# A change to a kernel

A Trainium2 kernel in Tile. Each change is traced through the code before it is run; then its result is given, and at the end why.

## The inputs

From the reference program:

~~~python
D_MODEL = 1024
BATCH = 1
SEQ = 1024
DEPTH = 1
FOX_HEADS = 8
FOX_HEAD_DIM = 64
FOX_WIDTH = FOX_HEADS * FOX_HEAD_DIM
Q_BLOCK = 128
GLA_HEADS = 4
GLA_KEY_DIM = 64
GLA_VAL_DIM = 128
GLA_K_WIDTH = GLA_HEADS * GLA_KEY_DIM
GLA_V_WIDTH = GLA_HEADS * GLA_VAL_DIM
GLA_GATE_RANK = 16
GLA_TAU = 16.0
GLA_CHUNK = 64
POOL_WINDOWS = (2, 4, 8, 16)
POOL_GROUPS = len(POOL_WINDOWS)
POOL_GROUP_DIM = 128
POOL_WIDTH = POOL_GROUPS * POOL_GROUP_DIM
N_BRANCHES = 3
RMS_EPS = 1e-6
IN_SPLITS = (FOX_WIDTH, FOX_WIDTH, FOX_WIDTH, FOX_HEADS,
             GLA_K_WIDTH, GLA_K_WIDTH, GLA_V_WIDTH, GLA_GATE_RANK,
             POOL_WIDTH,
             FOX_WIDTH, GLA_V_WIDTH, POOL_WIDTH,
             N_BRANCHES * D_MODEL)
IN_WIDTH = sum(IN_SPLITS)
kernel_name = 'hybrid_fox_gla_pool_gated_block'
_drawn_inputs = setup_inputs
def setup_inputs(seed: int = 0) -> dict:
    key = jax.random.key(seed)
    ks = jax.random.split(key, 18)
    f32 = jnp.float32
    def nrm(k, shape, std):
        return jax.random.normal(k, shape, f32) * std
    return {
        'x': nrm(ks[0], (BATCH, SEQ, D_MODEL), 1.0),
        'c': nrm(ks[1], (BATCH, D_MODEL), 1.0),
        'w_ada': nrm(ks[2], (DEPTH, D_MODEL, 3 * D_MODEL), 0.5 * D_MODEL ** -0.5),
        'b_ada': nrm(ks[3], (DEPTH, 3 * D_MODEL), 0.01),
        'g_pre': 1.0 + nrm(ks[4], (DEPTH, D_MODEL), 0.1),
        'g_post': 1.0 + nrm(ks[5], (DEPTH, D_MODEL), 0.1),
        'w_in': nrm(ks[6], (DEPTH, D_MODEL, IN_WIDTH), D_MODEL ** -0.5),
        'b_forget': 2.0 + nrm(ks[7], (DEPTH, FOX_HEADS), 0.5),
        'w_gla_gate': nrm(ks[8], (DEPTH, GLA_GATE_RANK, GLA_K_WIDTH), GLA_GATE_RANK ** -0.5),
        'b_gla_gate': nrm(ks[9], (DEPTH, GLA_K_WIDTH), 0.1),
        'g_gla_norm': 1.0 + nrm(ks[10], (DEPTH, GLA_V_WIDTH), 0.1),
        'w_pool': nrm(ks[11], (DEPTH, POOL_GROUPS, POOL_GROUP_DIM, POOL_GROUP_DIM), POOL_GROUP_DIM ** -0.5),
        'pool_scale': 1.0 + nrm(ks[12], (DEPTH, POOL_WIDTH), 0.1),
        'w_br_fox': nrm(ks[13], (DEPTH, FOX_WIDTH, D_MODEL), FOX_WIDTH ** -0.5),
        'w_br_gla': nrm(ks[14], (DEPTH, GLA_V_WIDTH, D_MODEL), GLA_V_WIDTH ** -0.5),
        'w_br_pool': nrm(ks[15], (DEPTH, POOL_WIDTH, D_MODEL), POOL_WIDTH ** -0.5),
        'w_out': nrm(ks[16], (DEPTH, D_MODEL, D_MODEL), D_MODEL ** -0.5),
    }
def setup_inputs(seed=0):
    import zlib
    import numpy as np
    out = dict(_drawn_inputs(seed))
    spreads = {}
    factors = {'b_ada': 4.411, 'b_gla_gate': 5.77, 'g_gla_norm': 2.82, 'pool_scale': 3.156}
    for name, (base, spread) in spreads.items():
        noise = np.random.default_rng([zlib.crc32(name.encode()), seed]).standard_normal(out[name].shape)
        drawn = base * np.exp(spread * noise) if base else spread * noise
        out[name] = jnp.asarray(drawn.astype(out[name].dtype))
    for name, factor in factors.items():
        out[name] = (out[name] * factor).astype(out[name].dtype)
    return out
~~~

## The kernel

This version passes the check below. Parts that the changes do not touch are left out, as marked.

~~~python
from contextlib import ExitStack
import concourse.bass as bass
import concourse.tile as tile
from concourse import bass_utils, mybir
from concourse.masks import make_identity
from concourse._compat import with_exitstack
F32 = mybir.dt.float32
F32R = mybir.dt.float32r
U32 = mybir.dt.uint32
AF = mybir.ActivationFunctionType
ALU = mybir.AluOpType
AX = mybir.AxisListType
PSUM = bass.MemoryType.PSUM
P = 128
S = 1024
D = 1024
HALF = 512
NK = D // P
EPS = 1e-6
C_FQ, C_FK, C_FV, C_FF = 0, 512, 1024, 1536
C_GQ, C_GK, C_GV, C_LR = 1544, 1800, 2056, 2568
C_PU, C_ZF, C_ZG, C_ZP, C_M = 2584, 3096, 3608, 4120, 4632
@with_exitstack
def kernel_body(
# ... lines 25 to 27 left out
    c: bass.AP,
    w_ada: bass.AP,
    b_ada: bass.AP,
    g_pre: bass.AP,
# ... lines 32 to 44 left out
):
    nc = tc.nc
    V, A, G, T = nc.vector, nc.scalar, nc.gpsimd, nc.tensor
    def pool(name, bufs=1, side="left", space=None):
        kw = dict(name=name, bufs=bufs, reuse_waits="tile")
        if space is not None:
            kw["space"] = space
        else:
            kw["side"] = side
        return tc.tile_pool(**kw)
    def open_pool(name, **kw):
        stack = ExitStack()
        return stack.enter_context(pool(name, **kw)), stack
    def after(later, earlier):
        tc.add_manual_dep(later.ins, earlier.ins.name,
                          mybir.DependencyInfo(mybir.DependencyClass.NoSync, mybir.DependencyReason.DATA),
                          reason="issue order")
    def halves():
        return ((0, slice(0, HALF)), (1, slice(HALF, S)))
    cst = ctx.enter_context(pool("cst"))
    wp, wp_stack = open_pool("wp")
    ps_acc = ctx.enter_context(pool("ps_acc", bufs=2, space=PSUM))
    BANKS = {"a": 2, "b": 1, "c": 2, "d": 1}
    def bank(tag, name, shape=(P, HALF)):
        if tag == "acc":
            return ps_acc.tile(list(shape), F32, tag="acc", name=name, bufs=2)
        return ps_acc.tile(list(shape), F32, tag=tag, name=name, bufs=BANKS[tag])
    dram = ctx.enter_context(tc.tile_pool(name="dram", bufs=1, space=bass.MemoryType.DRAM))
    def spill(name, n):
        return [dram.tile([P, S], F32, tag=f"{name}{j}", name=f"{name}{j}") for j in range(n)]
# ... lines 75 to 80 left out
    fc_dram = dram.tile([8, S], F32, tag="fc_d", name="fc_d")
    v_dram = [dram.tile([S, 256], F32, tag=f"v_d{b}", name=f"v_d{b}") for b in range(2)]
    hp, hp_stack = open_pool("hp")
    def const(shape, name, dt=F32):
        return cst.tile(shape, dt, tag=name, name=name)
    def split(raw, hi, lo, scale=1.0, E=None):
        i = A.activation(hi, raw, AF.Copy, scale=scale)
        if scale == 1.0:
            j = (E or V).tensor_tensor(out=lo, in0=raw, in1=hi.bitcast(F32), op=ALU.subtract)
        else:
            j = V.scalar_tensor_tensor(
                out=lo, in0=raw, scalar=scale, in1=hi.bitcast(F32), op0=ALU.mult, op1=ALU.subtract
            )
        return i, j
    def wtile(tag, name, dt=F32R, shape=(P, NK, P)):
        return wp.tile(list(shape), dt, tag=tag, name=name, bufs=1 if tag == "wr" else 3)
    def load_w(src, name):
        raw = wtile("wr", f"wr_{name}", F32)
        nc.sync.dma_start(raw, src.rearrange("(k p) e -> p k e", p=P))
        hi, lo = wtile("wh", f"wh_{name}"), wtile("wl", f"wl_{name}")
        split(raw, hi, lo)
        return hi, lo
    def load_w_in(col, name):
        return load_w(w_in[0, :, col : col + P], name)
    def load_w_256(src, name):
        parts = []
        for kh in range(2):
            rows = src[kh * 512 : (kh + 1) * 512, :].rearrange("(k p) e -> p k e", p=P)
            raw = wtile("wr", f"wr_{name}{kh}", F32, (P, 4, 256))
            nc.sync.dma_start(raw, rows)
            hi, lo = (wtile(t, f"{t}_{name}{kh}", shape=(P, 4, 256)) for t in ("wh", "wl"))
            split(raw, hi, lo)
            parts.append((hi, lo))
        return parts
    def mm3(ps, wh, wl, rh, rl, first, last):
        T.matmul(ps, wh, rh, start=first, stop=False)
        T.matmul(ps, wh, rl, start=False, stop=False)
        T.matmul(ps, wl, rh, start=False, stop=last)
    hh, hl = [], []
    def proj_T(col, name, evac, tag_pool=None):
        wh, wl = load_w_in(col, name)
        for i, hs in halves():
            ps = ps_acc.tile([P, HALF], F32, tag="acc", name=f"ps_{name}{i}")
            for k in range(NK):
                mm3(ps, wh[:, k, :], wl[:, k, :], hh[k][:, hs], hl[k][:, hs], k == 0, k == NK - 1)
            with tc.high_priority():
                evac(i, hs, ps)
    def proj_N256(col, name, evac):
        parts = load_w_256(w_in[0, :, col : col + 256], name)
        for st in range(S // P):
            sl = slice(st * P, (st + 1) * P)
            ps = ps_acc.tile([P, 256], F32, tag="acc", name=f"ps_{name}{st}")
            for k in range(NK):
                wh, wl = parts[k // 4]
                wh, wl = wh[:, k % 4, :], wl[:, k % 4, :]
                T.matmul(ps, hh[k][:, sl], wh, start=(k == 0), stop=False)
                T.matmul(ps, hh[k][:, sl], wl, start=False, stop=False)
                T.matmul(ps, hl[k][:, sl], wh, start=False, stop=(k == NK - 1))
            with tc.high_priority():
                evac(st, ps)
    shr, shr_stack = open_pool("shr", side="right")
    XT = ["x0", "x1", "x2", "x3", "x4", "x5"]
    GT = ["g0", "g1", "g2", "g3"]
    def sh(tag, name, shape=(P, S), dt=F32):
        return shr.tile(list(shape), dt, tag=tag, name=name, bufs=3 if tag == "t" else 1)
    for tag in GT + XT + ["t"] * 3:
        sh(tag, f"{tag}_")
    gq, gk, cum = [None] * 2, [None] * 2, [None] * 2
    gla_c, gla_c_stack = open_pool("gla_c", side="right")
    gmask = gla_c.tile([P, 6, 64], F32, tag="gmask", name="gmask")
    sel4 = gla_c.tile([P, 4, P], F32R, tag="sel4", name="sel4")
    wg_sb = gla_c.tile([16, 256], F32, tag="wg_sb", name="wg_sb")
    ident = const([P, P], "ident")
    make_identity(nc, ident)
    c32 = const([P, 1], "c32")
    G.memset(c32, 1.0 / 32.0)
    one_col = const([P, 1], "one_col")
    V.memset(one_col, 1.0)
    colv = const([P, 64], "colv")
    b_f = const([64, 1], "b_f")
    V.memset(b_f, 0.0)
    sc = const([P, NK], "sc")
    modc = const([P, 3, NK], "modc")
    LV = [16, 8, 4, 2]
    G.memset(gmask, 1.0)
# ... lines 166 to 168 left out
        G.affine_select(out=m, in_=m, pattern=[[-2 * b, n], [0, b]], base=0, channel_multiplier=1,
                        compare_op=ALU.is_ge, fill=0.0)
        G.affine_select(out=m, in_=m, pattern=[[2 * b, n], [0, b]], base=b - 1, channel_multiplier=-1,
                        compare_op=ALU.is_ge, fill=0.0)
    for li, top in ((4, 1), (5, 0)):
        m = gmask[:, li, :]
        G.affine_select(out=m, in_=m, pattern=[[-2, 64]], base=0, channel_multiplier=1,
                        compare_op=ALU.is_ge, fill=0.0)
        G.affine_select(out=m, in_=m, pattern=[[2, 64]], base=top, channel_multiplier=-1,
                        compare_op=ALU.is_ge, fill=0.0)
    for h in range(4):
        V.tensor_copy(sel4[:, h, :], ident[:, 32 * h : 32 * h + 1].to_broadcast([P, P]))
    st_pool, st_stack = open_pool("start", side="right")
    vec = st_pool.tile([32, P], F32, tag="vec", name="vec")
    vec2 = st_pool.tile([10, P], F32, tag="vec2", name="vec2")
    def rows(eng, tile_, dst, n, src):
        eng.dma_start(tile_[dst : dst + n, :], src.rearrange("o (t p) -> (o t) p", p=P))
    rows(nc.scalar, vec, 0, 8, c)
    rows(nc.scalar, vec, 8, 16, b_ada[:, 0 : 2 * D])
    rows(nc.scalar, vec, 24, 8, g_pre)
    wa = []
    def load_wa(kt):
        parts = []
        for z in range(2):
            col = z * D + kt * P
            t = sh((GT + ["t"] * 3)[(2 * kt + z) % 7], f"wa{kt}{z}", (P, NK, P))
            nc.sync.dma_start(t, w_ada[0, :, col : col + P].rearrange("(k p) e -> p k e", p=P))
            parts.append(t)
        wa.append(parts)
    xn = [st_pool.tile([P, D], F32, tag=f"xn{st}", name=f"xn{st}") for st in range(8)]
    def load_x(st):
        nc.sync.dma_start(xn[st], x[0, st * P : (st + 1) * P, :])
    for st in range(4):
        load_x(st)
    load_wa(0)
    for st in range(4, 8):
        load_x(st)
    xT = [hp.tile([P, S], F32, tag=(f"hl{k + 1}" if k < 7 else "hh7"), name=f"xT{k}") for k in range(NK)]
    ss = st_pool.tile([P, 8], F32, tag="ss", name="ss")
    def norm_x(hf):
        hs = slice(hf * HALF, (hf + 1) * HALF)
        sl = slice(4 * hf, 4 * hf + 4)
        for st in range(4 * hf, 4 * hf + 4):
            junk = hp.tile([P, D], F32, tag=f"hh{5 + st % 2}", name=f"junk{st}")
            if st % 2 == 0:
                A.activation(junk, xn[st], AF.Square, accum_out=ss[:, st : st + 1])
            else:
                V.tensor_tensor_reduce(out=junk, in0=xn[st], in1=xn[st], scale=1.0, scalar=0.0,
                                       op0=ALU.mult, op1=ALU.add, accum_out=ss[:, st : st + 1])
        V.tensor_scalar(out=ss[:, sl], in0=ss[:, sl], scalar1=1.0 / D, scalar2=EPS, op0=ALU.mult, op1=ALU.add)
        A.activation(ss[:, sl], ss[:, sl], AF.Sqrt)
        V.reciprocal(ss[:, sl], ss[:, sl])
        pR = bank("da"[hf], f"pR{hf}", (P, 4, P))
        for j in range(4):
            T.matmul(pR[:, j, :], ss[:, 4 * hf + j : 4 * hf + j + 1].to_broadcast([P, P]), ident, start=True, stop=True)
        A.copy(rT[:, hs], pR.rearrange("p a b -> p (a b)"))
    def transpose_x(hf, k0, k1):
        hs = slice(hf * HALF, (hf + 1) * HALF)
        for kt in range(k0, k1):
            px = bank((("a", "a", "c", "c"), ("c", "c", "acc", "acc"))[hf][kt % 4], f"px{kt}{hf}")
            for j in range(4):
                T.transpose(px[:, j * P : (j + 1) * P], xn[4 * hf + j][:, kt * P : (kt + 1) * P], ident)
            if kt % 2 == 0:
                A.copy(xT[kt][:, hs], px)
            else:
                V.tensor_copy(xT[kt][:, hs], px)
    def start_w(col, name, tags):
        raw = wtile(("wh", "wl")[name == "gk0"], f"wr_{name}", F32)
        nc.sync.dma_start(raw, w_in[0, :, col : col + P].rearrange("(k p) e -> p k e", p=P))
        hi = sh(tags[0], f"wh_{name}", (P, NK, P), F32R)
        lo = sh(tags[1], f"wl_{name}", (P, NK, P), F32R)
        return raw, hi, lo
    def split_w(w, k0, k1):
        raw, hi, lo = w
        split(raw[:, k0:k1, :], hi[:, k0:k1, :], lo[:, k0:k1, :])
    def modulation(kt):
        if kt > 0 and kt + 2 < NK:
            load_wa(kt + 2)
        pr = bank("b", f"pr{kt}", (P, 2, P))
        for z in range(2):
            for k in range(NK):
                j = k % 4
                T.matmul(pr[32 * j : 32 * j + 32, z, :], sc[:, k : k + 1].to_broadcast([P, 32]), wa[kt][z][:, k, :],
                         start=(k < 4), stop=(k >= 4))
        ar = st_pool.tile([P, 2, P], F32, tag="ar", name=f"ar{kt}", bufs=2)
        A.copy(ar, pr)
        pt = bank("d", f"pt{kt}", (P, 2, P))
        for j in range(2):
            T.transpose(pt[:, j, :], ar[:, j, :], ident)
        mc = st_pool.tile([P, 2], F32, tag="mc", name=f"mc{kt}", bufs=2)
        V.tensor_reduce(mc, pt.rearrange("p a (g r) -> p a g r", r=32)[:, :, :, 0], axis=AX.X, op=ALU.add)
        V.tensor_tensor(out=modc[:, 0, kt : kt + 1], in0=mc[:, 0:1], in1=bsh[:, kt : kt + 1], op=ALU.add)
        V.tensor_tensor(out=mc[:, 1:2], in0=mc[:, 1:2], in1=bsc[:, kt : kt + 1], op=ALU.add)
        V.scalar_tensor_tensor(out=modc[:, 1, kt : kt + 1], in0=mc[:, 1:2], scalar=1.0,
                               in1=gpre[:, kt : kt + 1], op0=ALU.add, op1=ALU.mult)
    def modulate(kt):
        hh.append(hp.tile([P, S], F32R, tag=f"hh{kt}", name=f"hh{kt}"))
        hl.append(hp.tile([P, S], F32R, tag=f"hl{kt}", name=f"hl{kt}"))
        for hf, hs in halves():
            E = V if kt < 2 else G
            E.tensor_tensor(out=xT[kt][:, hs], in0=xT[kt][:, hs], in1=rT[:, hs], op=ALU.mult)
            ht = st_pool.tile([P, HALF], F32, tag="ht", name=f"ht{kt}{hf}", bufs=3)
            V.tensor_scalar(out=ht, in0=xT[kt][:, hs], scalar1=modc[:, 1, kt : kt + 1],
                            scalar2=modc[:, 0, kt : kt + 1], op0=ALU.mult, op1=ALU.add)
            split(ht, hh[kt][:, hs], hl[kt][:, hs])
    transpose_x(0, 0, NK)
    rT = st_pool.tile([P, S], F32, tag="xn0", name="rT")
    pc = bank("d", "pc", (P, 32))
    T.transpose(pc, vec, ident[0:32, 0:32])
    V.tensor_copy(colv[:, 0:32], pc)
    cv, bsh, bsc, gpre = colv[:, 0:8], colv[:, 8:16], colv[:, 16:24], colv[:, 24:32]
    th8 = st_pool.tile([P, 8], F32, tag="th8", name="th8")
    A.activation(th8, cv, AF.Tanh, scale=0.5)
    sc8 = st_pool.tile([P, 8], F32, tag="sc8", name="sc8")
    V.scalar_tensor_tensor(out=sc8, in0=th8, scalar=1.0, in1=cv, op0=ALU.add, op1=ALU.mult)
    V.tensor_scalar(out=sc, in0=sc8, scalar1=0.5, scalar2=None, op0=ALU.mult)
    norm_x(0)
    modulation(0)
    norm_x(1)
    transpose_x(1, 0, 2)
    wn = st_pool.tile([P, NK, 64], F32, tag="wn", name="wn")
    V.memset(wn, 0.0)
    nc.sync.dma_start(wn[:, :, 0:16], w_in[0, :, C_LR : C_LR + 16].rearrange("(k p) e -> p k e", p=P))
    nc.sync.dma_start(wn[:, :, 32:40], w_in[0, :, C_FF : C_FF + 8].rearrange("(k p) e -> p k e", p=P))
    wnr = st_pool.tile([P, NK, P], F32R, tag="wnr", name="wnr")
    split(wn[:, 0:2, :], wnr[:, 0:2, 0:64], wnr[:, 0:2, 64:128])
    wq = start_w(C_GQ, "gq0", ("x3", "x4"))
    wk = start_w(C_GK, "gk0", ("x5", "x2"))
    nc.sync.dma_start(b_f[32:40, :], b_forget.rearrange("o e -> e o"))
    rows(nc.sync, vec2, 0, 4, g_gla_norm)
    rows(nc.sync, vec2, 4, 4, pool_scale)
    rows(nc.sync, vec2, 8, 2, b_gla_gate)
    nc.sync.dma_start(wg_sb, w_gla_gate[0])
    load_wa(1)
    load_wa(2)
    modulate(0)
    split_w(wq, 0, 2)
    split_w(wk, 0, 2)
    transpose_x(1, 2, 4)
    modulation(1)
    ps_q = [bank("acc", f"ps_gq0{i}") for i in range(2)]
    ps_n = [bank("a", f"ps_n{i}") for i in range(2)]
    ps_k = [bank("c", f"ps_gk0{i}") for i in range(2)]
    pc2 = bank("d", "pc2", (P, 10))
    T.transpose(pc2, vec2, ident[0:10, 0:10])
    V.tensor_copy(colv[:, 32:42], pc2)
    ggn, psc, bgate = colv[:, 32:36], colv[:, 36:40], colv[:, 40:42]
    def first_products(kt):
        f, l = kt == 0, kt == NK - 1
        for i, hs in halves():
            if f:
                T.matmul(ps_n[i], wnr[:, kt, :], hh[kt][:, hs], start=True, stop=False)
            T.matmul(ps_n[i][0:64, :], wnr[:, kt, 0:64], hl[kt][:, hs], start=False, stop=False)
            if not f:
                T.matmul(ps_n[i], wnr[:, kt, :], hh[kt][:, hs], start=False, stop=l)
        for (_, wh, wl), pss in ((wq, ps_q), (wk, ps_k)):
            for i, hs in halves():
                mm3(pss[i], wh[:, kt, :], wl[:, kt, :], hh[kt][:, hs], hl[kt][:, hs], f, l)
    transpose_x(1, 4, NK)
    for kt in range(NK):
        if kt == 0:
            modulate(1)
            split(wn[:, 2:NK, :], wnr[:, 2:NK, 0:64], wnr[:, 2:NK, 64:128])
        if kt % 2 == 0 and kt + 2 < NK:
            split_w(wq, kt + 2, kt + 4)
            split_w(wk, kt + 2, kt + 4)
        if kt + 2 < NK:
            modulation(kt + 2)
        if 0 < kt < NK - 1:
            modulate(kt + 1)
        first_products(kt)
    SCL = 0.125
    def evac_q(p):
        return lambda i, hs, ps: A.activation(gq[p][:, hs], ps, AF.Copy, scale=SCL)
    def evac_k(p):
        return lambda i, hs, ps: A.copy(gk[p][:, hs], ps)
    for p in range(2):
        gq[p], gk[p], cum[p] = (sh(XT[3 * p + n], f"{nm}{p}") for n, nm in enumerate(("gq", "gk", "cum")))
    lrf = sh("t", "lrf", (64, S))
    lrT = lrf[0:16, :]
    ffx = lrf
    for i, hs in halves():
        evac_q(0)(i, hs, ps_q[i])
        evac_k(0)(i, hs, ps_k[i])
        nt = st_pool.tile([64, HALF], F32, tag="nt", name=f"nt{i}", bufs=2)
        A.copy(nt, ps_n[i][64:128, :])
        V.tensor_tensor(out=lrT[:, hs], in0=ps_n[i][0:16, :], in1=nt[0:16, :], op=ALU.add)
        V.scalar_tensor_tensor(out=ffx[32:40, hs], in0=ps_n[i][32:40, :], scalar=b_f[32:40, :], in1=nt[32:40, :],
                               op0=ALU.add, op1=ALU.add)
    def log_sigmoid(xt, n, name, tag):
        w = xt.shape[-1]
        e = sh(tag[0], f"{name}e", (P, w))[n, :]
        a = sh(tag[1], f"{name}a", (P, w))[n, :]
        l = sh(tag[2], f"{name}l", (P, w))[n, :]
        V.scalar_tensor_tensor(out=e, in0=xt, scalar=-1.0, in1=xt, op0=ALU.mult, op1=ALU.min)
        A.activation(e, e, AF.Exp)
        A.activation(l, e, AF.Ln, bias=1.0)
        V.tensor_scalar(out=a, in0=e, scalar1=1.0, scalar2=-1.0, op0=ALU.add, op1=ALU.add)
        V.tensor_tensor(out=a, in0=a, in1=e, op=ALU.subtract)
        V.scalar_tensor_tensor(out=l, in0=xt, scalar=0.0, in1=l, op0=ALU.min, op1=ALU.subtract)
        V.tensor_tensor(out=l, in0=l, in1=a, op=ALU.add)
        return l
    st_stack.close()
    ogla = [None] * 4
    gt_, gt_stack = open_pool("gla_tail", side="right")
    gp, gp_stack = open_pool("gla", side="right")
    def forget_logs():
        r8 = slice(32, 40)
        lf = log_sigmoid(ffx[r8, :], r8, "lf", GT[0:3])
        fcum = sh(GT[3], "fcum", (64, S))
        V.tensor_tensor_scan(out=fcum[r8, :], data0=one_col[r8, :].to_broadcast([8, S]), data1=lf, initial=0.0,
                             op0=ALU.mult, op1=ALU.add)
        nc.sync.dma_start(fc_dram, fcum[r8, :])
    vg = [[None] * 8 for _ in range(2)]
    def evac_vg(b):
        def f(st, ps):
            t = gp.tile([P, 256], F32, tag="vg", name=f"vg{b}{st}", bufs=10)
            A.copy(t, ps)
            vg[b][st] = t
        return f
    def evac_vf(b):
        def f(st, ps):
            t = gp.tile([P, 256], F32, tag="vf", name=f"vf{b}{st}", bufs=3)
            A.copy(t, ps)
            nc.sync.dma_start(v_dram[b][st * P : (st + 1) * P, :], t)
        return f
    msq = [gt_.tile([P, HALF], F32, tag=f"msq{p}", name=f"msq{p}") for p in range(2)]
    def gates(p):
        xt = sh(GT[3], f"lx{p}")
        for i, hs in halves():
            ps = bank("b", f"psl{p}{i}")
            T.matmul(ps, wg_sb[:, p * P : (p + 1) * P], lrT[:, hs], start=True, stop=True)
            A.activation(xt[:, hs], ps, AF.Identity, bias=bgate[:, p : p + 1])
        l = log_sigmoid(xt, slice(0, P), f"gl{p}", GT[0:3])
        V.tensor_scalar(out=l, in0=l, scalar1=1.0 / 16.0, scalar2=None, op0=ALU.mult)
        for cc in range(8):
            cs = slice(cc * P, (cc + 1) * P)
            V.tensor_tensor_scan(out=cum[p][:, cs], data0=one_col.to_broadcast([P, P]), data1=l[:, cs], initial=0.0,
                                 op0=ALU.mult, op1=ALU.add)
    qbd = []
    for i in range(3):
        t = gp.tile([P, 4, 2, 64], F32, tag=f"qbd{i}", name=f"qbd{i}")
        G.memset(t, 0.0)
        qbd.append(t)
    scs = []
    for i in range(2):
        t = gp.tile([P, 4, P], F32, tag=f"scs{i}", name=f"scs{i}")
        G.memset(t, 0.0)
        scs.append(t)
    qrot = [0]
    srot = [0]
    state = [None, None]
    def level_ops(p, hs, b, uid):
        n = HALF // (2 * b)
        cv4 = cum[p][:, hs].rearrange("p (n t b) -> p n t b", t=2, b=b)
        q4 = gq[p][:, hs].rearrange("p (n t b) -> p n t b", t=2, b=b)
        ref = cv4[:, :, 0, b - 1 : b].to_broadcast([P, n, b])
        e = gp.tile([P, n, 2, b], F32, tag="e", name=f"e{uid}", bufs=2)
        G.tensor_tensor(out=e[:, :, 0, :], in0=ref, in1=cv4[:, :, 0, :], op=ALU.subtract)
        G.tensor_tensor(out=e[:, :, 1, :], in0=cv4[:, :, 1, :], in1=ref, op=ALU.subtract)
        A.activation(e, e, AF.Exp)
        kt_ = gp.tile([P, HALF], F32, tag="kt_", name=f"kt{uid}", bufs=2)
        V.tensor_tensor(out=kt_, in0=gk[p][:, hs], in1=e.rearrange("p n t b -> p (n t b)"), op=ALU.mult)
        qb = next_qbd()
        for h in range(2):
            r = slice(64 * h, 64 * h + 64)
            if b <= 64:
                nb = 64 // b
# ... lines 437 to 443 left out
    def next_qbd():
        t = qbd[qrot[0] % 3]
        qrot[0] += 1
        return t
    def last_ops(p, hs, uid):
# ... lines 449 to 451 left out
        e = gp.tile([P, HALF // 2], F32, tag="e", name=f"eo{uid}", bufs=2)
        V.tensor_tensor(out=e, in0=cv2[:, :, 1], in1=cv2[:, :, 0], op=ALU.subtract)
        A.activation(e, e, AF.Exp)
        kt_ = gp.tile([P, HALF // 2, 2], F32, tag="kt_", name=f"ko{uid}", bufs=2)
        V.tensor_tensor(out=kt_[:, :, 0], in0=k2[:, :, 0], in1=e, op=ALU.mult)
        A.copy(kt_[:, :, 1], k2[:, :, 1])
        res = []
        for par in (1, 0):
            qb = next_qbd()
            for h in range(2):
                r = slice(64 * h, 64 * h + 64)
                V.tensor_copy(qb[r, :, h, :], q2[r, :, par].rearrange("p (c n) -> p c n", n=64))
            res.append(qb)
        return kt_.rearrange("p n t -> p (n t)"), res[0], gk[p][:, hs], res[1]
    mark = []
    def gla_unit(p, hf):
        hs = slice(hf * HALF, (hf + 1) * HALF)
        uid = f"{p}{hf}"
        cum3 = cum[p][:, hs].rearrange("p (c t) -> p c t", t=P)
        ec = gp.tile([P, HALF], F32, tag="e", name=f"ec{uid}", bufs=2)
        A.activation(ec, cum[p][:, hs], AF.Exp)
        qe = gp.tile([P, HALF], F32, tag="qe", name=f"qe{uid}", bufs=2)
        V.tensor_tensor(out=qe, in0=gq[p][:, hs], in1=ec, op=ALU.mult)
        el = gp.tile([P, 4], F32, tag="el", name=f"el{uid}", bufs=2)
        V.tensor_copy(el, ec.rearrange("p (c t) -> p c t", t=P)[:, :, P - 1])
        ek = gp.tile([P, HALF], F32, tag="e", name=f"ek{uid}", bufs=2)
        V.tensor_tensor(out=ek.rearrange("p (c t) -> p c t", t=P),
                        in0=cum3[:, :, P - 1 : P].to_broadcast([P, 4, P]), in1=cum3, op=ALU.subtract)
        A.activation(ek, ek, AF.Exp)
        kh = gp.tile([P, HALF], F32, tag="kh", name=f"kh{uid}")
        V.tensor_tensor(out=kh, in0=gk[p][:, hs], in1=ek, op=ALU.mult)
        sc = [scs[0], scs[1]]
        def put(cp, lv, mi, ps):
            dst = sc[cp]
            if lv == 64:
                A.copy(dst[0:64, :, 64:128], ps[0:64])
            elif lv == 32:
                A.copy(dst[0:32, :, 32:64], ps[0:32, :, 0:32])
                A.copy(dst[64:96, :, 96:128], ps[64:96, :, 32:64])
            elif lv >= 2:
                n = 64 // lv
                d = dst.rearrange("p c (n t b) -> p c n t b", t=2, b=lv)[:, :, :, 1, :]
                m = gmask[:, mi, :].rearrange("p (n b) -> p n b", b=lv).unsqueeze(1).to_broadcast([P, 4, n, lv])
                V.copy_predicated(d, m.bitcast(U32), ps.rearrange("p c (n b) -> p c n b", b=lv))
            else:
                d = dst.rearrange("p c (n t) -> p c n t", t=2)[:, :, :, 1 if lv == 1 else 0]
                m = gmask[:, mi, :].unsqueeze(1).to_broadcast([P, 4, 64])
                V.copy_predicated(d, m.bitcast(U32), ps)
        def emit(lv_list):
            for cp in range(2):
                pl = bank("a", f"psc{uid}{lv_list[0][0]}{cp}", (P, 4, len(lv_list), 64))
                for li, (lv, mi, kt_, qb) in enumerate(lv_list):
                    for c2 in range(2):
                        cc = cp * 2 + c2
                        T.matmul(pl[:, 2 * c2 : 2 * c2 + 2, li, :], kt_[:, cc * P : (cc + 1) * P], qb[:, cc],
                                 start=True, stop=True)
                for li, (lv, mi, kt_, qb) in enumerate(lv_list):
                    put(cp, lv, mi, pl[:, :, li, :])
        lvls = [64, 32, 16, 8, 4, 2]
        mis = [None, None, 0, 1, 2, 3]
        for a in range(0, 6, 2):
            lst = []
            for j in (a, a + 1):
                kt_, qb = level_ops(p, hs, lvls[j], f"{uid}_{lvls[j]}")
                lst.append((lvls[j], mis[j], kt_, qb))
            emit(lst)
        k1, q1, k0, q0 = last_ops(p, hs, uid)
        emit([(1, 4, k1, q1), (0, 5, k0, q0)])
        ops_ = [bank("c", f"pso{uid}{h}") for h in range(2)]
        for cc in range(4):
            ch = hf * 4 + cc
            ts_ = slice(cc * P, (cc + 1) * P)
            vt = vg[p][ch]
            for h in range(2):
                T.matmul(ops_[h][:, ts_], vt[:, h * P : (h + 1) * P], sc[cc // 2][:, (cc % 2) * 2 + h, :],
                         start=True, stop=(ch == 0))
            for h in range(2):
                if ch > 0:
                    r = slice(64 * h, 64 * h + 64)
                    T.matmul(ops_[h][:, ts_], state[p][r, :], qe[r, ts_], start=False, stop=True)
            if ch < 7:
                pk = bank("b", f"pk{uid}{cc}", (P, P))
                T.transpose(pk, kh[:, ts_], ident)
                kn = gp.tile([P, P], F32, tag="kn", name=f"kn{uid}{cc}", bufs=2)
                A.copy(kn, pk)
                pd = bank("d", f"pd{uid}{cc}", (P, P))
                for h in range(2):
                    T.matmul(pd[64 * h : 64 * h + 64, :], kn[:, 64 * h : 64 * h + 64], vt[:, h * P : (h + 1) * P],
                             start=True, stop=True)
                sn = gp.tile([P, P], F32, tag="S", name=f"S{uid}{cc}", bufs=3)
                if ch == 0:
                    V.tensor_copy(sn, pd)
                else:
                    i = V.scalar_tensor_tensor(out=sn, in0=state[p], scalar=el[:, cc : cc + 1], in1=pd,
                                           op0=ALU.mult, op1=ALU.add)
                state[p] = sn
                if (p, hf, cc) == (0, 0, 2):
                    mark.append(i)
        pm = bank("d", f"pm{uid}")
        o2s = []
        for h in range(2):
            hd = 2 * p + h
            if hf == 0:
                ogla[hd] = gt_.tile([P, S], F32, tag="ogla", name=f"ogla{hd}", bufs=2)
            A.activation(ogla[hd][:, hs], ops_[h], AF.Copy, scale=ggn[:, hd : hd + 1])
            o2 = gp.tile([P, HALF], F32, tag="o2", name=f"o2{uid}{h}", bufs=2)
            A.activation(o2, ops_[h], AF.Square)
            o2s.append(o2)
        for h in range(2):
            r = 32 * (2 * hf + h)
            T.matmul(pm[r : r + 32, :], c32.to_broadcast([P, 32]), o2s[h], start=True, stop=True)
        r = slice(64 * hf, 64 * hf + 64)
        V.tensor_scalar(out=msq[p][r, :], in0=pm[r, :], scalar1=32.0 / P, scalar2=EPS, op0=ALU.mult, op1=ALU.add)
    last = []
    def rms_gla(p):
        A.activation(msq[p], msq[p], AF.Sqrt)
        last.append(V.reciprocal(msq[p], msq[p]))
        rr = sh(GT[0], f"rr{p}", dt=F32R)
        rh, rl = rr[:, 0:HALF], rr[:, HALF:S]
        split(msq[p], rh, rl)
        for h in range(2):
            hd = 2 * p + h
            for hf, hs in halves():
                pb = bank("c", f"pb{hd}{hf}")
                T.matmul(pb, sel4[:, 2 * hf + h, :], rh, start=True, stop=False)
# ... lines 577 to 597 left out
    NH = NK // 2
    LO, HI = slice(0, HALF), slice(HALF, S)
# ... lines 600 to 602 left out
    TQ = {"T2": tq, "T3": tq, "T4": tr}
    for nm in ("T3", "T2", "T4"):
        for k in range(NH):
            for part in "hl":
                TQ[nm].tile([P, HALF], F32R, tag=f"{nm}{part}{k}", name=f"{nm}{part}{k}_")
    def small(tag, name, bufs=2, dt=F32):
        bufs = SB.get(tag, bufs)
        return sp.tile([P, HALF], dt, tag=tag, name=name, bufs=bufs)
    T1, T2, T3, T4 = [], [], [], []
    wrot = [0]
    def wt(name, dt=F32R):
        wrot[0] += 1
        return sh((["t"] * 3 + XT)[(wrot[0] - 1) % 9], name, dt=dt)
    def h_combos():
        late = []
        for k in range(NH):
# ... lines 619 to 628 left out
            for lst, src, nm in ((T2, b22, "T2"), (T3, b12, "T3"), (T4, b21, "T4")):
                hi = TQ[nm].tile([P, HALF], F32R, tag=f"{nm}h{k}", name=f"{nm}h{k}")
                lo = TQ[nm].tile([P, HALF], F32R, tag=f"{nm}l{k}", name=f"{nm}l{k}")
# ... lines 632 to 634 left out
        for k in range(NH):
            split(late[k], hh[k][:, HI], hl[k][:, HI])
            T1.append((hh[k][:, HI], hl[k][:, HI]))
    def load_seven(col, name):
        raw = []
        for kh in range(2):
            t = wtile(("wr", "wh")[kh], f"wr_{name}{kh}", F32, (P, NH, 256))
# ... lines 642 to 646 left out
        def st(n, in0, in1, op):
            t = tmp[(n - 1) // 2][:, (LO, HI)[(n - 1) % 2]].rearrange("p (k e) -> p k e", k=NH)
            G.tensor_tensor(out=t, in0=in0, in1=in1, op=op)
            return t
# ... lines 651 to 662 left out
    SB = {"p1": 1}
    def seven(col, name, dst, post):
        ws = load_seven(col, name)
        o = [dst(0), dst(1)]
        def prod(n, rhs):
            ps = bank(("acc", "a", "c", "a", "c", "b", "d")[n], f"pp{n}_{name}")
            hi, lo = ws[n]
            for k in range(NH):
                rh, rl = rhs(k)
                mm3(ps, hi[:, k, :], lo[:, k, :], rh, rl, k == 0, k == NH - 1)
            return ps
        def plus(E, dst, a, b):
            with tc.high_priority():
                E.tensor_tensor(out=dst, in0=a, in1=b, op=ALU.add)
        def out_(E, j, i, a, b):
            hs = (LO, HI)[i]
            plus(E, o[j][:, hs], a, b)
            post(j, i, hs)
# ... lines 681 to 703 left out
        out_(V, 1, 0, ps, u2)
    def plain(col, name, dst, post):
        for j in range(2):
            o = dst(j)
            def ev(i, hs, ps):
                A.copy(o[:, hs], ps)
                post(j, i, hs)
            proj_T(col + j * P, f"{name}{j}", ev)
    def pair(col, name, f, fin, fn=None):
        o, done = {}, {}
        def dst(j):
            o[j] = big(f"o{j}_{name}") if f is plain else small_out(j, name)
            return o[j]
        def post(j, i, hs):
            if fn is not None:
                with tc.high_priority():
                    fn(o[j][:, hs], f"{name}{j}{i}")
            done[j] = done.get(j, 0) + 1
            if done[j] == 2:
                fin(j, o[j])
# ... lines 724 to 726 left out
    def to_dram(tiles):
        return lambda j, t: stores.append(nc.sync.dma_start(tiles[j], t))
    brot = [0]
    def big(name, dt=F32):
        brot[0] += 1
        return sh(GT[brot[0] % 2], name, dt=dt)
    def parts_to_dram(t, hi_d, lo_d, name, scale=1.0, hi=None):
        if hi is None:
            hi = big(f"hi_{name}", F32R)
        split(t, hi, t.bitcast(F32R), scale)
        nc.sync.dma_start(hi_d, hi.bitcast(F32))
        nc.sync.dma_start(lo_d, t)
    def fin_qk(q, hd_, ld_, scale, name):
        return lambda j, t: parts_to_dram(t, hd_[2 * q + j], ld_[2 * q + j], f"{name}{q}{j}", scale)
    def og_parts(h):
        g, t = big(f"og_in{h}"), big(f"szg{h}")
        nc.sync.dma_start(g, og_dram[h])
        nc.sync.dma_start(t, szg_dram[h])
        G.tensor_tensor(out=t, in0=t, in1=g, op=ALU.mult)
        parts_to_dram(t, ogh_dram[h], ogl_dram[h], f"og{h}", hi=g.bitcast(F32R))
    def small_out(j, name):
        return wtile(("wh", "wl")[j], f"o{j}_{name}", F32, (P, S))
    def silu2(t, name):
        th = small("v", f"th{name}")
        A.activation(th, t, AF.Tanh, scale=0.5)
        V.scalar_tensor_tensor(out=t, in0=th, scalar=1.0, in1=t, op0=ALU.add, op1=ALU.mult)
    def tanh_m(t, name):
        A.activation(t, t, AF.Tanh, scale=0.5)
# ... lines 755 to 759 left out
        cur, sh = u, 1
# ... lines 761 to 766 left out
        V.tensor_tensor(out=cur[:, 0 : w - 1], in0=cur[:, 0 : w - 1], in1=rc[:, 0 : w - 1], op=ALU.mult)
        V.tensor_tensor(out=u[:, 0 : w - 1], in0=cur[:, 0 : w - 1], in1=u[:, 0 : w - 1], op=ALU.subtract)
        V.scalar_tensor_tensor(out=u[:, w - 1 : S], in0=cur[:, w - 1 : S], scalar=1.0 / w, in1=u[:, w - 1 : S],
                               op0=ALU.mult, op1=ALU.subtract)
    def fin_pool(q, d):
        def f(j, t):
            g = 2 * q + j
            raw = sp.tile([P, P], F32, tag="wpr", name=f"wpr{g}")
            nc.sync.dma_start(raw, w_pool[0, g])
            wph = sp.tile([P, P], F32R, tag="wph", name=f"wph{g}")
            wpl = sp.tile([P, P], F32R, tag="wpl", name=f"wpl{g}")
# ... lines 778 to 805 left out
    def load_kl(p, h):
        r3 = (2 * p + h) % 3
        t = sh(GT[0], f"kl{p}{h}", dt=F32R) if r3 == 0 else fq_.tile([P, S], F32R, tag=f"kl{r3}", name=f"kl{p}{h}")
        for rows_ in (slice(0, 64), slice(64, 128)):
            nc.sync.dma_start(t[rows_, :].bitcast(F32), fkl_dram[p][64 * h : 64 * h + 64, :])
        kl[p, h] = t
# ... lines 812 to 828 left out
    def chunks(W):
        if W <= HALF:
            return [(0, W)]
        return [(0, HALF), (HALF, W)]
    ahead = {}
    def scores(p, h, i):
        uid = f"{p}{h}{i}"
        W = (i + 1) * P
        q_t = hq[p, h][:, i * P : (i + 1) * P]
        fd = cst.tile([P, P], F32, tag="Fd", name=f"Fd{uid}", bufs=2)
        G.affine_select(out=fd, in_=Fb[p, h][:, i * P : W], pattern=[[-1, P]], base=0,
                        channel_multiplier=1, compare_op=ALU.is_ge, fill=1e30)
        if trot[0] % 6 < 3:
            t = sh("t", f"t{uid}")
        else:
            t = fp.tile([P, S], F32, tag="t2", name=f"t{uid}", bufs=3)
        trot[0] += 1
        mx = cst.tile([P, 4], F32, tag="mx", name=f"mx{uid}", bufs=3)
# ... lines 847 to 864 left out
        ng = cst.tile([P, 1], F32, tag="ng", name=f"ng{uid}", bufs=3)
        V.tensor_reduce(ng, mx[:, 0:nm], axis=AX.X, op=ALU.max, negate=True)
        sm = cst.tile([P, 1], F32, tag="sm", name=f"sm{uid}", bufs=3)
        A.activation(t[:, :W], t[:, :W], AF.Exp, bias=ng[:, 0:1], accum_out=sm)
        V.reciprocal(sm, sm)
        V.tensor_scalar(out=t[:, :W], in0=t[:, :W], scalar1=sm[:, 0:1], scalar2=None, op0=ALU.mult)
        return t
    def start_ahead():
        load_kl(0, 0)
        load_qk(0)
        for i in (7, 6):
            ahead[0, 0, i] = scores(0, 0, i)
# ... lines 877 to 891 left out
    def load_y(src, name):
        raw = yp.tile([P, NK, P], F32, tag="wr", name=f"wr_{name}", bufs=2)
        nc.sync.dma_start(raw[:, 0:4, :], src.rearrange("(k p) e -> p k e", p=P))
        hi = yp.tile([P, 4, P], F32R, tag="wh", name=f"wh_{name}", bufs=2)
        lo = yp.tile([P, 4, P], F32R, tag="wl", name=f"wl_{name}", bufs=2)
        split(raw[:, 0:4, :], hi, lo, 0.25)
        return hi, lo
# ... lines 899 to 901 left out
    def load_v(b):
        for kh in (1, 0):
            t = fq_.tile([P, 4, 256], F32, tag="vf", name=f"vf{b}{kh}", bufs=3)
            nc.sync.dma_start(t, v_dram[b][kh * HALF : (kh + 1) * HALF, :].rearrange("(k p) e -> p k e", p=P))
            vf[b, kh] = t
    def attention(p):
        ofox[p] = fp.tile([P, S], F32, tag="ofox", name=f"ofox{p}", bufs=2)
        for g in range(3, -1, -1):
            nkb = 2 * g + 2
            pts = {}
            for h in range(2):
                for kg in range((nkb + 3) // 4):
                    pts[h, kg] = fp.tile([P, 4, 256], F32, tag="PT", name=f"PT{p}{g}{h}{kg}", bufs=4)
# ... lines 915 to 936 left out
        z = yp.tile([P, S], F32, tag="z", name=f"szf{p}")
# ... lines 938 to 941 left out
        G.tensor_tensor(out=z, in0=o, in1=z, op=ALU.mult)
# ... lines 943 to 946 left out
        G.tensor_tensor(out=z.bitcast(F32R), in0=z, in1=o, op=ALU.subtract)
        nc.sync.dma_start(ofh_dram[p], o)
        nc.sync.dma_start(ofl_dram[p], z)
    def ld(name, src):
        t = yp.tile([P, S], F32, tag="ld", name=name, bufs=2)
        if src is not None:
            nc.sync.dma_start(t, src)
        return t
# ... lines 955 to 959 left out
    def og_tiles(b, k):
        pl = oga if b else ogf
        oh = pl.tile([P, S], F32R, tag="ogh", name=f"ogh{b}{k}", bufs=4)
        ol = pl.tile([P, S], F32R, tag="ogl", name=f"ogl{b}{k}", bufs=4)
        og[b][k] = (oh, ol)
        return oh, ol
    def og_load(b, k):
        oh, ol = og_tiles(b, k)
        nc.sync.dma_start(oh.bitcast(F32), og_hi[b][k])
        return nc.sync.dma_start(ol.bitcast(F32), og_lo[b][k])
    pre = {}
    def y_tile(b, j, mode, banks=("acc", "acc")):
        wbr = (w_br_fox, w_br_gla, w_br_pool)[b]
        wh, wl = pre.pop((b, j)) if (b, j) in pre else load_y(wbr[0, :, j * P : (j + 1) * P], f"y{b}{j}")
        t = ld(f"m_in{b}{j}", m_dram[b * 8 + j])
        if mode == "first":
            merged[j] = mA.tile([P, S], F32, tag="mA", name=f"mrg{j}", bufs=8)
        if mode == "last":
            mh[j] = mA.tile([P, S], F32R, tag="mA", name=f"mh{j}", bufs=8)
            ml[j] = mB.tile([P, S], F32R, tag="mB", name=f"ml{j}", bufs=8)
        for i, hs in halves():
# ... lines 981 to 989 left out
            else:
                E = G if j < 7 else V
                E.tensor_tensor(out=t[:, hs], in0=t[:, hs], in1=merged[j][:, hs], op=ALU.add)
                split(t[:, hs], mh[j][:, hs], ml[j][:, hs])
    gb = yp.tile([P, D], F32, tag="gb", name="gb")
    stores.append(nc.sync.dma_start(gb, b_ada[0:1, 2 * D : 3 * D].to_broadcast([P, D])))
    def gate_part(q):
        raw = yp.tile([P, NK, P], F32, tag="wr", name=f"wrg{q}", bufs=2)
        nc.sync.dma_start(raw, w_ada[0, :, 2 * D + q * P : 2 * D + (q + 1) * P].rearrange("(k p) e -> p k e", p=P))
        ps = ps_acc.tile([P, HALF], F32, tag="acc", name=f"psg{q}")
# ... lines 1000 to 1002 left out
        gr = yp.tile([P, P], F32, tag="gr", name=f"gr{q}", bufs=2)
        A.copy(gr, ps[:, 0:P])
        pg = ps_acc.tile([P, HALF], F32, tag="acc", name=f"pg{q}")
        T.matmul(pg[:, 0:P], c32.to_broadcast([P, P]), gr, start=True, stop=True)
        qs = slice(q * P, (q + 1) * P)
        V.tensor_tensor(out=gb[:, qs], in0=pg[:, 0:P], in1=gb[:, qs], op=ALU.add)
# ... lines 1009 to 1027 left out
    KEEP = 3
# ... lines 1029 to 1043 left out
    def load_wo(k2, n):
        raw = yp.tile([P, 2, HALF], F32, tag="wr", name=f"wro{k2}{n}", bufs=2)
        nc.sync.dma_start(raw, w_out[0, k2 * 256 : (k2 + 1) * 256, n * HALF : (n + 1) * HALF].rearrange(
            "(k p) e -> p k e", p=P))
        hi = wo.tile([P, 2, HALF], F32R, tag=f"woh{k2}{n}", name=f"woh{k2}{n}")
        lo = wo.tile([P, 2, HALF], F32R, tag=f"wol{k2}{n}", name=f"wol{k2}{n}")
        split(raw, hi, lo)
        woh.append(hi)
        wol.append(lo)
# ... lines 1053 to 1057 left out
    V.tensor_tensor(out=gb, in0=gb, in1=gpo, op=ALU.mult)
    for st in range(8):
        sl = slice(st * P, (st + 1) * P)
        xr = ld(f"xr{st}", x[0, sl, :])
        y = ogf.tile([P, D], F32, tag="ogh", name=f"yo{st}", bufs=4)
        jk = ogf.tile([P, D], F32, tag="ogl", name=f"jk{st}", bufs=4)
        s2 = yp.tile([P, 4], F32, tag="s2", name=f"s2{st}", bufs=2)
# ... lines 1065 to 1076 left out
        r = yp.tile([P, 1], F32, tag="r", name=f"r{st}", bufs=2)
        V.tensor_reduce(r, s2[:, 0 : len(cuts) - 1], axis=AX.X, op=ALU.add)
        V.tensor_scalar(out=r, in0=r, scalar1=1.0 / D, scalar2=EPS, op0=ALU.mult, op1=ALU.add)
# ... lines 1080 to 1091 left out
_INS = ['x', 'c', 'w_ada', 'b_ada', 'g_pre', 'g_post', 'w_in', 'b_forget', 'w_gla_gate', 'b_gla_gate',
        'g_gla_norm', 'w_pool', 'pool_scale', 'w_br_fox', 'w_br_gla', 'w_br_pool', 'w_out']
_OUTS = [((1, 1024, 1024), 'float32')]
def kernel(**inputs):
# ... lines 1096 to 1102 left out
    for name in _INS:
        a = _np.ascontiguousarray(inputs[name])
        arrays[f"in_{name}_dram"] = a
        args.append(nc.dram_tensor(f"in_{name}_dram", a.shape, _mybir.dt.from_np(a.dtype), kind="ExternalInput").ap())
    for i, (shape, dtype) in enumerate(_OUTS):
        dt = _mybir.dt.from_np(_np.dtype(dtype))
        args.append(nc.dram_tensor(f"out_{i}_dram", shape, dt, kind="ExternalOutput").ap())
# ... lines 1110 to 1115 left out
~~~

## The check

Each version is built for the chip and then run in the instruction-level simulator with its race detector on. The run must end, and the outputs must be finite and agree with the reference within bounds. A version can fail by a data race, a semaphore race, a deadlock, NaN or inf, wrong values, a read of memory that it has not written, or a refusal by the build. The simulator fills memory that was never written with NaN and refuses most reads of bytes that still belong to an earlier tile. Tile gives a tile its slot at its first write; tiles of one tag take their slots in the order in which the code first writes them, while other ready work may be reordered; a deadlock over slots is found when the kernel is built.

## Change 1, to the kernel above

~~~diff
--- before.py
+++ after.py
@@ -187,28 +187,27 @@
     rows(nc.scalar, vec, 8, 16, b_ada[:, 0 : 2 * D])
     rows(nc.scalar, vec, 24, 8, g_pre)
     wa = []
-    def load_wa(kt):
-        parts = []
+    ring = [0]
+    def load_wa(j):
+        parts = {}
         for z in range(2):
-            col = z * D + kt * P
-            t = sh((GT + ["t"] * 3)[(2 * kt + z) % 7], f"wa{kt}{z}", (P, NK, P))
-            nc.sync.dma_start(t, w_ada[0, :, col : col + P].rearrange("(k p) e -> p k e", p=P))
-            parts.append(t)
+            for kh in range(2):
+                t = sh((GT + ["t"] * 3 + XT[0:2])[ring[0] % 9], f"wa{j}{z}{kh}", (P, 4, 256))
+                ring[0] += 1
+                col = z * D + j * 256
+                nc.sync.dma_start(t, w_ada[0, kh * 512 : (kh + 1) * 512, col : col + 256].rearrange(
+                    "(k p) e -> p k e", p=P))
+                parts[z, kh] = t
         wa.append(parts)
     xn = [st_pool.tile([P, D], F32, tag=f"xn{st}", name=f"xn{st}") for st in range(8)]
-    def load_x(st):
+    for st in range(8):
         nc.sync.dma_start(xn[st], x[0, st * P : (st + 1) * P, :])
-    for st in range(4):
-        load_x(st)
     load_wa(0)
-    for st in range(4, 8):
-        load_x(st)
     xT = [hp.tile([P, S], F32, tag=(f"hl{k + 1}" if k < 7 else "hh7"), name=f"xT{k}") for k in range(NK)]
     ss = st_pool.tile([P, 8], F32, tag="ss", name="ss")
-    def norm_x(hf):
-        hs = slice(hf * HALF, (hf + 1) * HALF)
-        sl = slice(4 * hf, 4 * hf + 4)
-        for st in range(4 * hf, 4 * hf + 4):
+    def norm_x(g):
+        sl = slice(2 * g, 2 * g + 2)
+        for st in (2 * g, 2 * g + 1):
             junk = hp.tile([P, D], F32, tag=f"hh{5 + st % 2}", name=f"junk{st}")
             if st % 2 == 0:
                 A.activation(junk, xn[st], AF.Square, accum_out=ss[:, st : st + 1])
@@ -218,10 +217,9 @@
         V.tensor_scalar(out=ss[:, sl], in0=ss[:, sl], scalar1=1.0 / D, scalar2=EPS, op0=ALU.mult, op1=ALU.add)
         A.activation(ss[:, sl], ss[:, sl], AF.Sqrt)
         V.reciprocal(ss[:, sl], ss[:, sl])
-        pR = bank("da"[hf], f"pR{hf}", (P, 4, P))
-        for j in range(4):
-            T.matmul(pR[:, j, :], ss[:, 4 * hf + j : 4 * hf + j + 1].to_broadcast([P, P]), ident, start=True, stop=True)
-        A.copy(rT[:, hs], pR.rearrange("p a b -> p (a b)"))
+        a, b = 2 * g, 2 * g + 1
+        A.activation(xn[a], xn[a], AF.Copy, scale=ss[:, a : a + 1])
+        V.tensor_scalar(out=xn[b], in0=xn[b], scalar1=ss[:, b : b + 1], scalar2=None, op0=ALU.mult)
     def transpose_x(hf, k0, k1):
         hs = slice(hf * HALF, (hf + 1) * HALF)
         for kt in range(k0, k1):
@@ -241,38 +239,35 @@
     def split_w(w, k0, k1):
         raw, hi, lo = w
         split(raw[:, k0:k1, :], hi[:, k0:k1, :], lo[:, k0:k1, :])
-    def modulation(kt):
-        if kt > 0 and kt + 2 < NK:
-            load_wa(kt + 2)
-        pr = bank("b", f"pr{kt}", (P, 2, P))
+    def modulation(j):
+        pr = bank("b", f"pr{j}", (P, 2, 256))
         for z in range(2):
-            for k in range(NK):
-                j = k % 4
-                T.matmul(pr[32 * j : 32 * j + 32, z, :], sc[:, k : k + 1].to_broadcast([P, 32]), wa[kt][z][:, k, :],
-                         start=(k < 4), stop=(k >= 4))
-        ar = st_pool.tile([P, 2, P], F32, tag="ar", name=f"ar{kt}", bufs=2)
-        A.copy(ar, pr)
-        pt = bank("d", f"pt{kt}", (P, 2, P))
-        for j in range(2):
-            T.transpose(pt[:, j, :], ar[:, j, :], ident)
-        mc = st_pool.tile([P, 2], F32, tag="mc", name=f"mc{kt}", bufs=2)
-        V.tensor_reduce(mc, pt.rearrange("p a (g r) -> p a g r", r=32)[:, :, :, 0], axis=AX.X, op=ALU.add)
-        V.tensor_tensor(out=modc[:, 0, kt : kt + 1], in0=mc[:, 0:1], in1=bsh[:, kt : kt + 1], op=ALU.add)
-        V.tensor_tensor(out=mc[:, 1:2], in0=mc[:, 1:2], in1=bsc[:, kt : kt + 1], op=ALU.add)
-        V.scalar_tensor_tensor(out=modc[:, 1, kt : kt + 1], in0=mc[:, 1:2], scalar=1.0,
-                               in1=gpre[:, kt : kt + 1], op0=ALU.add, op1=ALU.mult)
+            for kh in range(2):
+                for k in range(4):
+                    T.matmul(pr[32 * k : 32 * k + 32, z, :], sc[:, 4 * kh + k : 4 * kh + k + 1].to_broadcast([P, 32]),
+                             wa[j][z, kh][:, k, :], start=(kh == 0), stop=(kh == 1))
+        ar = st_pool.tile([P, 4, P], F32, tag="ar", name=f"ar{j}", bufs=2)
+        A.copy(ar, pr.rearrange("p z (c e) -> p (z c) e", e=P))
+        if j == 1:
+            load_wa(3)
+        pt = bank("d", f"pt{j}", (P, 4))
+        for i in range(4):
+            T.matmul(pt[:, i : i + 1], ar[:, i, :], c32, start=True, stop=True)
+        js = slice(2 * j, 2 * j + 2)
+        mc = st_pool.tile([P, 2], F32, tag="mc", name=f"mc{j}", bufs=2)
+        V.tensor_tensor(out=modc[:, 0, js], in0=pt[:, 0:2], in1=bsh[:, js], op=ALU.add)
+        V.tensor_tensor(out=mc, in0=pt[:, 2:4], in1=bsc[:, js], op=ALU.add)
+        V.tensor_tensor(out=modc[:, 1, js], in0=mc, in1=gpre[:, js], op=ALU.mult)
     def modulate(kt):
         hh.append(hp.tile([P, S], F32R, tag=f"hh{kt}", name=f"hh{kt}"))
         hl.append(hp.tile([P, S], F32R, tag=f"hl{kt}", name=f"hl{kt}"))
         for hf, hs in halves():
-            E = V if kt < 2 else G
-            E.tensor_tensor(out=xT[kt][:, hs], in0=xT[kt][:, hs], in1=rT[:, hs], op=ALU.mult)
-            ht = st_pool.tile([P, HALF], F32, tag="ht", name=f"ht{kt}{hf}", bufs=3)
+            ht = xT[kt][:, hs]
+            if kt == NK - 1:
+                ht = st_pool.tile([P, HALF], F32, tag="ht", name=f"ht{hf}", bufs=2)
             V.tensor_scalar(out=ht, in0=xT[kt][:, hs], scalar1=modc[:, 1, kt : kt + 1],
                             scalar2=modc[:, 0, kt : kt + 1], op0=ALU.mult, op1=ALU.add)
             split(ht, hh[kt][:, hs], hl[kt][:, hs])
-    transpose_x(0, 0, NK)
-    rT = st_pool.tile([P, S], F32, tag="xn0", name="rT")
     pc = bank("d", "pc", (P, 32))
     T.transpose(pc, vec, ident[0:32, 0:32])
     V.tensor_copy(colv[:, 0:32], pc)
@@ -282,9 +277,13 @@
     sc8 = st_pool.tile([P, 8], F32, tag="sc8", name="sc8")
     V.scalar_tensor_tensor(out=sc8, in0=th8, scalar=1.0, in1=cv, op0=ALU.add, op1=ALU.mult)
     V.tensor_scalar(out=sc, in0=sc8, scalar1=0.5, scalar2=None, op0=ALU.mult)
-    norm_x(0)
+    V.tensor_scalar(out=bsc, in0=bsc, scalar1=1.0, scalar2=None, op0=ALU.add)
+    for g in range(2):
+        norm_x(g)
+    transpose_x(0, 0, NK)
+    for g in range(2, 4):
+        norm_x(g)
     modulation(0)
-    norm_x(1)
     transpose_x(1, 0, 2)
     wn = st_pool.tile([P, NK, 64], F32, tag="wn", name="wn")
     V.memset(wn, 0.0)
@@ -304,8 +303,7 @@
     modulate(0)
     split_w(wq, 0, 2)
     split_w(wk, 0, 2)
-    transpose_x(1, 2, 4)
-    modulation(1)
+    transpose_x(1, 2, NK)
     ps_q = [bank("acc", f"ps_gq0{i}") for i in range(2)]
     ps_n = [bank("a", f"ps_n{i}") for i in range(2)]
     ps_k = [bank("c", f"ps_gk0{i}") for i in range(2)]
@@ -316,25 +314,19 @@
     def first_products(kt):
         f, l = kt == 0, kt == NK - 1
         for i, hs in halves():
-            if f:
-                T.matmul(ps_n[i], wnr[:, kt, :], hh[kt][:, hs], start=True, stop=False)
-            T.matmul(ps_n[i][0:64, :], wnr[:, kt, 0:64], hl[kt][:, hs], start=False, stop=False)
-            if not f:
-                T.matmul(ps_n[i], wnr[:, kt, :], hh[kt][:, hs], start=False, stop=l)
+            T.matmul(ps_n[i], wnr[:, kt, :], hh[kt][:, hs], start=f, stop=False)
+            T.matmul(ps_n[i], wnr[:, kt, :], hl[kt][:, hs], start=False, stop=l)
         for (_, wh, wl), pss in ((wq, ps_q), (wk, ps_k)):
             for i, hs in halves():
                 mm3(pss[i], wh[:, kt, :], wl[:, kt, :], hh[kt][:, hs], hl[kt][:, hs], f, l)
-    transpose_x(1, 4, NK)
     for kt in range(NK):
         if kt == 0:
-            modulate(1)
             split(wn[:, 2:NK, :], wnr[:, 2:NK, 0:64], wnr[:, 2:NK, 64:128])
         if kt % 2 == 0 and kt + 2 < NK:
             split_w(wq, kt + 2, kt + 4)
             split_w(wk, kt + 2, kt + 4)
-        if kt + 2 < NK:
-            modulation(kt + 2)
-        if 0 < kt < NK - 1:
+            modulation(kt // 2 + 1)
+        if kt + 1 < NK:
             modulate(kt + 1)
         first_products(kt)
     SCL = 0.125
~~~

### Trace

1. Diff, in order.
   - `load_wa(j)`: four tiles (P,4,256) per call, tags from a ring over g0..g3, t×3, x0, x1. All x loads now precede `load_wa(0)`.
   - `norm_x(g)`: two row tiles per call. The `pR`/`rT` broadcast goes (banks d and a, tag xn0), and `xn` is scaled in place.
   - `modulation(j)`: two column blocks per call; `pr` (P,2,256) in bank b, `ar` (P,4,P), `load_wa(3)` when j == 1, `pt` (P,4) in bank d made by matmuls with `c32`, `mc` (P,2), `modc` columns 2j:2j+2.
   - `modulate`: the rT multiply goes; the affine is in place in `xT[kt]`, except kt 7, which uses `ht` with 2 bufs.
   - Driver: `bsc` += 1; norm 0,1, then transpose half 0, then norm 2,3, then modulation(0). `transpose_x(1, 2, NK)` is in one call.
   - `first_products`: both `ps_n` products are 128 wide. The loop calls `modulation(kt // 2 + 1)` on even kt below 6 and `modulate(kt + 1)` for kt below 7.

2. Ring slots. Each tile is 4·256·4 = 4096 B, as (P,NK,P) was. Call 0 takes ring 0..3 = g0..g3. Call 1 takes 4..7 = t,t,t,x0. Call 2 takes 8..11 = x1,g0,g1,g2. Call 3 takes 12..15 = g3,t,t,t. Call 2 needs g0..g2 back from wa[0], whose only readers are the matmuls of `modulation(0)`, written earlier. Call 3 needs g3 (wa[0]) and the three t slots (wa[1]), and it sits after the matmuls of `modulation(1)`. No earlier DMA on the sync queue waits for a later one. wq holds x3,x4 and wk holds x5,x2, so x0 and x1 do not clash. Later `gq0` (x0) and `gk0` (x1) follow wa[1] and wa[2], and `lrf` (t) follows wa[3]; all those readers come earlier in the code.

3. Is the contraction index right? Tile (z,kh) holds rows kh·512 + k·128 + p, and the stationary is `sc[:, 4 * kh + k : ...]`, the same block. For z=1, kh=1, k=3 that is rows 896..1023 with sc column 7. Columns are z·1024 + j·256, at most 1792..2047 for z=1, j=3, inside the shift and scale parts.

4. Written bits in `pr`. The tile is 2·256·4 = 2048 B, exactly one bank. For z=0, kh=0 starts in quadrants 0..3 separately and kh=1 adds. For z=1, kh=0 starts again and clears the bank's bits in that quadrant. The PSUM page of the Trainium skill says such a start clears bits, not data; z=0 has finished accumulating, so its data stay and nothing adds to them afterwards.

5. Reduction. `ar` gets `p z (c e) -> p (z c) e`, shape (P,4,P), index 2z+c. Each quadrant of 32 rows repeats one partial sum. `T.matmul(pt[:, i : i + 1], ar[:, i, :], c32)` gives, for e on the output partition, the sum over 128 rows divided by 32: 32·(four partials)/32, the full total. `G.memset(c32, 1.0 / 32.0)` wrote c32 earlier. Both operands are F32, K=128, M=128, N=1. Four starts in one bank touch disjoint columns with no accumulation, so the clears cost nothing. pt 0:2 are the shifts and pt 2:4 the scales of blocks 2j and 2j+1, matching `js`.

6. Was the +1 lost? The old code had `scalar=1.0 ... op0=ALU.add`. Now `V.tensor_scalar(out=bsc, in0=bsc, scalar1=1.0, ...)` runs once on colv 16:24, after `V.tensor_copy(colv[:, 0:32], pc)` and before the first `modulation`. mc = scale + b + 1, then × gpre: equal. Each Vector add takes one PSUM input (`pt`) and one SBUF input, which is legal. The later `colv[:, 32:42]` write is disjoint.

7. Normalisation. For g=0 ss columns 0,1 are written by `accum_out` on ScalarE and VectorE, then scale/eps, Sqrt, reciprocal on 0:2; g=3 covers 6:8. Every column is written before its read. `A.activation(xn[a], xn[a], AF.Copy, scale=ss[...])` takes a [P,1] scale, legal for ScalarE; the Vector in-place form has output and input at identical addresses, so split-port modes read each element before writing it. Half 0 transposes rows 0..3 after g=0,1; half 1 rows 4..7 after g=2,3. A row factor applied before the transpose equals multiplying by rT after it. No printed reader of rT is left.

8. Junk slots: junk0,2,4,6 in hh5 and junk1,3,5,7 in hh6, all written before `hh[5]` and `hh[6]`. xT0..xT6 sit in hl1..hl7 and xT7 in hh7.

9. In-place modulate. modulate(0): ht is xT0 (hl1); split writes hh0 and hl0, separate slots. modulate(1): ht is xT1 (hl2), writes hl1, whose tile xT0 had its last reads in modulate(0). modulate(4): xT4 in hl5, writes hl4 (xT3, finished). modulate(6): xT6 in hl7, writes hh6 and hl6. Each half reads only its own slice, and Tile orders write, hi read and lo read.

10. kt=7: can the hh7 slot deadlock? The first write of `hh7` at half 0 needs xT7 released, and xT7 is still read at half 1. That half-1 `V.tensor_scalar` writes a second `ht`; with bufs=2 and only kt 7 using the tag, both slots are free. It depends on nothing from the half-0 split, so it can be placed first and then release xT7. The lo subtraction of half 0 waits on ScalarE, but the ready Vector affine may go ahead of it. One buffer would have closed a cycle; two do not.

11. Modulation coverage. modulation(0) gives columns 0,1 for modulate(0) and modulate(1). kt=0 gives 2,3, with modulate(2) at kt=1. kt=2 gives 4,5, with modulate(4) at kt=3. kt=4 gives 6,7, with modulate(6) at kt=5 and modulate(7) at kt=6. wa[3] is appended at kt=0 and read at kt=4.

12. PSUM tags. All half-1 transposes (c,c,acc,acc) are first written before `ps_q` and `ps_k`, which are first written in `first_products(0)`. Bank d runs pc, pt0, pc2, pt1.., each evacuated before the next with no circular need. Bank counts remain 2+2+1+2+1 = 8.

13. `ps_n`: at kt=0 hh starts all 128 rows and hl adds all 128; kt=7 ends on hl. Rows 64..127 gain lo·hl, a tiny term of the true product, and `nt` is added to rows 0..15 and 32..39 as before. `wnr` 0:2 and 2:8 are both split before use.

14. Space: ar grows from 2·1024 to 2·2048 B, +2048; ht shrinks from 3·2048 to 2·2048 B, −2048. pt and mc are small, and rT reused xn0. Net zero.

15. Left-out lines in the listed functions could matter if they read rT or the old bsc; that is not guessed at. The riskiest new access is the write of hh7 over xT7 with two `ht` buffers, closed by `bufs=2` and by only kt 7 using that tag. A lesser doubt is the one-column fp32 matmul, for which the Trainium skill gives only an upper limit on columns. No fault was found, so the forecast is that the version passes.

Verdict before the run: it passes the check (chance of passing: 87 in 100).

### Result

The version passed the check. It also gave the right result on a Trainium2 chip.

## Why change 1 passed

A near version deadlocked:

~~~text
DeadlockException: Deadlock detected!
Tile hh7_718 (needed by I-721, InstActivation from kernel.py::87) is waiting for a slot of tag 'hh7' (without tag= or offset=, a tile's tag is its name) of pool 'hp' (bufs=1); all of that tag's slots are held by xT7_240.
Tile wr_fv00_1578 (needed by I-1579, InstDMACopy from kernel.py::110) is waiting for a slot of tag 'wr' of pool 'wp' (bufs=1); all of that tag's slots are held by wr_gk1_1299.
Tile wh_gk1_1301 (needed by I-1303, InstActivation from kernel.py::87) is waiting for a slot of tag 'wh' of pool 'wp' (bufs=3); all of that tag's slots are held by wh_gq1_1243, wh_gv00_824, wh_gv01_830.
[cut]
~~~

From that version to this one:

~~~diff
--- before.py
+++ after.py
@@ -191,6 +191,6 @@
     def load_wa(j):
         parts = {}
-        for kh in range(2):
-            for z in range(2):
+        for z in range(2):
+            for kh in range(2):
                 t = sh((GT + ["t"] * 3 + XT[0:2])[ring[0] % 9], f"wa{j}{z}{kh}", (P, 4, 256))
                 ring[0] += 1
@@ -242,6 +242,6 @@
     def modulation(j):
         pr = bank("b", f"pr{j}", (P, 2, 256))
-        for kh in range(2):
-            for z in range(2):
+        for z in range(2):
+            for kh in range(2):
                 for k in range(4):
                     T.matmul(pr[32 * k : 32 * k + 32, z, :], sc[:, 4 * kh + k : 4 * kh + k + 1].to_broadcast([P, 32]),
@@ -249,4 +249,6 @@
         ar = st_pool.tile([P, 4, P], F32, tag="ar", name=f"ar{j}", bufs=2)
         A.copy(ar, pr.rearrange("p z (c e) -> p (z c) e", e=P))
+        if j == 1:
+            load_wa(3)
         pt = bank("d", f"pt{j}", (P, 4))
         for i in range(4):
@@ -261,7 +263,10 @@
         hl.append(hp.tile([P, S], F32R, tag=f"hl{kt}", name=f"hl{kt}"))
         for hf, hs in halves():
-            V.tensor_scalar(out=xT[kt][:, hs], in0=xT[kt][:, hs], scalar1=modc[:, 1, kt : kt + 1],
+            ht = xT[kt][:, hs]
+            if kt == NK - 1:
+                ht = st_pool.tile([P, HALF], F32, tag="ht", name=f"ht{hf}", bufs=2)
+            V.tensor_scalar(out=ht, in0=xT[kt][:, hs], scalar1=modc[:, 1, kt : kt + 1],
                             scalar2=modc[:, 0, kt : kt + 1], op0=ALU.mult, op1=ALU.add)
-            split(xT[kt][:, hs], hh[kt][:, hs], hl[kt][:, hs])
+            split(ht, hh[kt][:, hs], hl[kt][:, hs])
     pc = bank("d", "pc", (P, 32))
     T.transpose(pc, vec, ident[0:32, 0:32])
@@ -294,6 +299,6 @@
     rows(nc.sync, vec2, 8, 2, b_gla_gate)
     nc.sync.dma_start(wg_sb, w_gla_gate[0])
-    for j in range(1, 4):
-        load_wa(j)
+    load_wa(1)
+    load_wa(2)
     modulate(0)
     split_w(wq, 0, 2)
~~~

The riskiest place is the last `modulate`. `xT7` lives in tag `hh7`, and `hh[7]` needs that same slot in `hp` (bufs=1). `hh7` is first written by the `split` activation.

In the near version that activation read `xT[kt][:, hs]` itself. At kt 7 the write of `hh7` waited for the release of `xT7`, while the same instruction was a reader of `xT7`. The message names exactly this: `hh7_718`, needed by `I-721` (InstActivation), waits while the slot is "held by xT7_240". The `wr` and `wh` waits printed after it are likely downstream.

The passing version puts the affine result in `ht` when `kt == NK - 1`, so `split` no longer reads `xT7`. With `bufs=2`, both halves can leave `xT7` before `hh7` is first written.

The deciding rule is that a slot is given at first write and only after all reads and writes of the old tile finish. It comes from the stated check and the message.

The near version also ran `kh` outside `z`. By the PSUM page, the start for z=1 would clear z=0's written bits, so the kh=1 product of z=0 would overwrite instead of add. That effect was not run, since the build stopped first. The `z`-outer loop avoids it.

The trace in hindsight. Step 10 decided it: it asked whether `hh7` can deadlock, noted that the half-1 affine depends on nothing from the half-0 split, and closed with two `ht` buffers. Its remark that one buffer would close a cycle follows from the code but was not run.

Step 4 closed the second real risk, the clearing of bits within one bank. Recounted: 2·256·4 = 2048 B, ring entries 12..15 = g3,t,t,t, `ar` +2048 B against `ht` −2048 B, banks 2+2+1+2+1 = 8. 

The chip run settles step 15's doubt about the one-column fp32 matmul. The pass settles the left-out lines for this version.

To carry over. When a tile is computed from an old tile that shares its only slot, check that the instruction making the first write does not read the old tile, and that staging buffers cover every piece still to be read from it.
